# A change to a kernel

A Trainium2 kernel in Tile for eight cores. Each change is traced through the code before it is run; then its result is given, and at the end why.

## The inputs

From the reference program:

~~~python
D_MODEL = 1024
BATCH = 1
SEQ = 512
DEPTH = 2
CHUNK = 64
N_META = 16
WINDOW = 128
WINDOW_CHUNKS = WINDOW // CHUNK
HEAD_DIM = 64
ATTN_WIDTH = D_MODEL // 2
N_Q_HEADS = ATTN_WIDTH // HEAD_DIM
N_KV_HEADS = max(1, N_Q_HEADS // 4)
GQA_GROUP = N_Q_HEADS // N_KV_HEADS
KV_WIDTH = N_KV_HEADS * HEAD_DIM
ROPE_THETA = 10000.0
POOL_WIDTH = D_MODEL - ATTN_WIDTH
POOL_SIZES = (2, 4, 8, 16)
N_POOL_GROUPS = len(POOL_SIZES)
POOL_GROUP = POOL_WIDTH // N_POOL_GROUPS
IN_WIDTH = ATTN_WIDTH + 2 * KV_WIDTH + POOL_WIDTH
MIX_WIDTH = ATTN_WIDTH + POOL_WIDTH
D_FF = ((8 * D_MODEL // 3 + 127) // 128) * 128
CONV_WIDTH = 3
EPS = 1e-6
NEG_INF = -1e30
kernel_name = "hymba_swa_sink_pool_convffn"
_drawn_inputs = setup_float32
def setup_float32(seed: int = 0) -> dict:
    key = jax.random.key(0)
    ks = jax.random.split(key, 17)
    def nrm(k, shape, scale):
        return scale * jax.random.normal(k, shape, jnp.float32)
    return {
        "x": nrm(ks[0], (BATCH, SEQ, D_MODEL), 1.0),
        "meta_tokens": nrm(ks[1], (N_META, D_MODEL), 1.0),
        "attn_norm_g": 1.0 + nrm(ks[2], (DEPTH, D_MODEL), 0.02),
        "w_in": nrm(ks[3], (DEPTH, D_MODEL, IN_WIDTH), D_MODEL ** -0.5),
        "q_norm_g": 1.0 + nrm(ks[4], (DEPTH, HEAD_DIM), 0.02),
        "k_norm_g": 1.0 + nrm(ks[5], (DEPTH, HEAD_DIM), 0.02),
        "sinks": nrm(ks[6], (DEPTH, N_Q_HEADS), 0.5),
        "w_pool": nrm(ks[7], (DEPTH, N_POOL_GROUPS, POOL_GROUP, POOL_GROUP), POOL_GROUP ** -0.5),
        "pool_scale": 1.0 + nrm(ks[8], (DEPTH, POOL_WIDTH), 0.02),
        "w_out": nrm(ks[9], (DEPTH, MIX_WIDTH, D_MODEL), MIX_WIDTH ** -0.5),
        "ffn_norm_g": 1.0 + nrm(ks[10], (DEPTH, D_MODEL), 0.02),
        "w_gate": nrm(ks[11], (DEPTH, D_MODEL, D_FF), D_MODEL ** -0.5),
        "w_up": nrm(ks[12], (DEPTH, D_MODEL, D_FF), D_MODEL ** -0.5),
        "conv_w": nrm(ks[13], (DEPTH, CONV_WIDTH, D_FF), CONV_WIDTH ** -0.5),
        "conv_b": nrm(ks[14], (DEPTH, D_FF), 0.01),
        "w_down": nrm(ks[15], (DEPTH, D_FF, D_MODEL), D_FF ** -0.5),
    }
def setup_float32(seed=0):
    import zlib
    import numpy as np
    out = dict(_drawn_inputs(seed))
    spreads = {}
    factors = {'attn_norm_g': 3.397,
     'q_norm_g': 8.0,
     'k_norm_g': 8.0,
     'sinks': 8.0,
     'pool_scale': 3.806,
     'ffn_norm_g': 2.938,
     'conv_b': 8.0}
    for name, (base, spread) in spreads.items():
        noise = np.random.default_rng([zlib.crc32(name.encode()), seed]).standard_normal(out[name].shape)
        drawn = base * np.exp(spread * noise) if base else spread * noise
        out[name] = __import__('jax').numpy.asarray(drawn.astype(out[name].dtype))
    for name, factor in factors.items():
        out[name] = (out[name] * factor).astype(out[name].dtype)
    return out
def setup_inputs():
    return {k: jnp.asarray(v).astype(jnp.bfloat16) for k, v in setup_float32(0).items()}
~~~

## The kernel

This version passes the check below. Parts that the changes do not touch are left out, as marked.

~~~python
import numpy as np
import ml_dtypes
from concourse import mybir
import concourse.bass as bass
F32 = mybir.dt.float32
BF = mybir.dt.bfloat16
ACT = mybir.ActivationFunctionType
ALU = mybir.AluOpType
AX = mybir.AxisListType
G8 = [list(range(8))]
CORES = ("core_a", "core_b", "hbm")
DEPTH, D, T, OWN, META, HID = 2, 1024, 80, 64, 16, 352
# ... lines 13 to 21 left out
        "conv_w": (None, None, CORES),
        "conv_b": (None, CORES),
    }
def _tables():
    bf = ml_dtypes.bfloat16
    inv = 1.0 / (10000.0 ** (np.arange(0, 64, 2, dtype=np.float64) / 64))
# ... lines 28 to 35 stand in the diff
        sgn = np.where((np.arange(128) % 64) < 32, -1.0, 1.0)[:, None]
        rope[c, :, 0] = np.cos(ang)
        rope[c, :, 1] = np.sin(ang) * sgn
        for g, w in enumerate(POOLS):
            for t in range(T):
                p = pos[t]
                lo = max(0, p - w + 1)
                n = p - lo + 1
                for s in range(lo, p + 1):
                    if t >= 64:
                        amat[c, 64 + s, g, t] += 1.0 / n
                    elif s >= 16 + 64 * c:
                        amat[c, s - 16 - 64 * c, g, t] += 1.0 / n
# ... lines 49 to 53 left out
    perm = np.zeros((128, 128), np.float32)
    blk = np.zeros((128, 128), np.float32)
# ... lines 56 to 63 left out
    return sel.astype(bf), rope, amat.astype(bf), ahalo.astype(bf), mask.astype(bf), perm, blk.astype(bf), np.eye(128, dtype=np.float32)
def kernel(tc, ins, outs):
    nc = tc.nc
    out = outs[0]
    sel_t, rope_t, a_t, ah_t, mask_t, perm_t, blk_t, eye_t = [nc.inline_tensor(a, name=f"tab{i}") for i, a in enumerate(_tables())]
    eyeb_t = nc.inline_tensor(np.eye(128).astype(ml_dtypes.bfloat16), name="tabeyeb")
    import contextlib
    with contextlib.ExitStack() as es:
        cst = es.enter_context(tc.sbuf_pool(name="cst", bufs=1))
        wts = es.enter_context(tc.sbuf_pool(name="wts", bufs=1))
        wk = es.enter_context(tc.sbuf_pool(name="wk", bufs=2))
        wk1 = es.enter_context(tc.sbuf_pool(name="wk1", bufs=1))
        psp = es.enter_context(tc.psum_pool(name="psp", bufs=8))
        def ps(shape, dt=F32):
            n = 1
            for s in shape[1:]:
                n *= s
            full = psp.tile([128, 512], F32, name="ps")
            ap = full[:] if dt == F32 else full[:].bitcast(dt)
            ap = ap[0:shape[0], 0:n]
            if len(shape) == 3:
                ap = ap.rearrange("p (a b) -> p a b", b=shape[2])
            elif len(shape) == 4:
                ap = ap.rearrange("p (a b c) -> p a b c", b=shape[2], c=shape[3])
            return ap
        mm = nc.tensor.matmul
        V, S, P = nc.vector, nc.scalar, nc.gpsimd
# ... lines 91 to 93 left out
        def after(dma, gate):
            tc.add_manual_dep(dma.ins, gate.ins.name, SYNC, reason="load order")
        def bc(ap, shape):
            return ap.to_broadcast(shape)
        xt = cst.tile([T, D], BF, name="xt")
        eyeb = cst.tile([128, 128], BF, name="eyeb")
        stg = cst.tile([22, 128], BF, name="stg")
# ... lines 101 to 116 stand in the diff
                win=wts.tile([128, 8, 768], BF, name=f"win{l}"),
                wq=wts.tile([128, 8, 4, 2, 64], BF, name=f"wq{l}"),
                wout=wts.tile([128, 8, D], BF, name=f"wout{l}"),
                wpool=wts.tile([128, 4, 128], BF, name=f"wpool{l}"),
                wg=wts.tile([128, 8, HID], BF, name=f"wg{l}"),
                wu=wts.tile([128, 8, HID], BF, name=f"wu{l}"),
                wd=wts.tile([128, 3, D], BF, name=f"wd{l}"),
            ))
# ... lines 125 to 131 stand in the diff
        sel = cst.tile([8, 5, 128], BF, name="sel")
        def ld_kv(l, ks):
            src = ins["w_in"][l].rearrange("(k p) c -> p k c", p=128)
            return nc.sync.dma_start(out=W[l]["win"][:, ks, 0:256], in_=src[:, ks, 512:768])
        def ld_u(l, ks):
            src = ins["w_in"][l].rearrange("(k p) c -> p k c", p=128)
            return nc.sync.dma_start(out=W[l]["win"][:, ks, 256:768], in_=src[:, ks, 768:1280])
        QT = []
        def ld_q(l, ks):
            src = ins["w_in"][l].rearrange("(k p) c -> p k c", p=128)
# ... lines 142 to 145 left out
        def cp_q(l, half, eng):
            ks = slice(4 * half, 4 * half + 4)
            for a in range(2):
                dst = W[l]["wq"][:, ks, :, a, :]
                src = QT[2 * l + half][:, :, 256 * a:256 * a + 256].rearrange("p k (s d) -> p k s d", d=64)
                if eng is S:
                    S.activation(dst, src, ACT.Copy)
                else:
                    eng.tensor_copy(dst, src)
        def ld_wpool(l):
            return nc.sync.dma_start(out=W[l]["wpool"][:], in_=ins["w_pool"][l].rearrange("g c d -> c g d"))
        def ld_wout_hi(l):
            wo = ins["w_out"][l]
            return [nc.sync.dma_start(out=W[l]["wout"][:, k:k + 2, :], in_=wo[128 * k:128 * k + 256, :].rearrange("(k p) c -> p k c", p=128))
                    for k in (4, 6)]
        def ld_wout_lo(l):
            wo = ins["w_out"][l]
            return [nc.sync.dma_start(out=W[l]["wout"][64 * a:64 * a + 64, 0:4, :],
                                      in_=wo[256 * a:256 * a + 256, :].rearrange("(s d) c -> d s c", d=64)) for a in range(2)]
        def ld_gu(l):
            return [nc.sync.dma_start(out=W[l][n][:], in_=ins[s][l].rearrange("(k p) c -> p k c", p=128))
                    for n, s in (("wg", "w_gate"), ("wu", "w_up"))]
        def ld_d(l):
# ... lines 169 to 179 stand in the diff
        P.dma_start(out=sel[:], in_=sel_t[:, :, :])
        P.dma_start(out=mrow[:], in_=mask_t[bass.ds(pidP, 1)].rearrange("o p t -> (o p) t"))
        P.dma_start(out=amat[:], in_=a_t[bass.ds(pidP, 1)].rearrange("o p a t -> (o p) a t"))
        P.dma_start(out=ahal[:], in_=ah_t[bass.ds(pidP, 1)].rearrange("o p a t -> (o p) a t"))
        P.dma_start(out=stb[16:24, :], in_=ins["pool_scale"].rearrange("l (k p) -> (l k) p", p=128))
        P.dma_start(out=stb[0:16, :], in_=ins["ffn_norm_g"].rearrange("l (k p) -> (l k) p", p=128))
        for b in range(3):
            P.dma_start(out=stb[24 + 6 * b:30 + 6 * b, 0:HT[b]],
                        in_=ins["conv_w"].rearrange("l i h -> (l i) h")[:, 128 * b:128 * b + HT[b]])
            P.dma_start(out=stb[42 + 2 * b:44 + 2 * b, 0:HT[b]], in_=ins["conv_b"][:, 128 * b:128 * b + HT[b]])
        ld_u(0, K0)
        ld_u(0, K1)
        ld_wpool(0)
        ones = cst.tile([128, 128], BF, name="ones")
        V.memset(ones[:], 1.0)
        onesd = cst.tile([128, 128], BF, name="onesd")
        V.memset(onesd[:], 1.0 / 128)
        pm = cst.tile([128, T], BF, name="pm")
# ... lines 198 to 209 stand in the diff
            xp = ps([128, 4, T], BF)
            for k in range(4):
                kk = half * 4 + k
                nc.tensor.transpose(xp[:, k, :], xt[:, kk * 128:kk * 128 + 128], eyeb[0:T, 0:T])
            xps.append(xp)
        stp = ps([128, 22], BF)
        nc.tensor.transpose(stp, stg[:], eyeb[0:22, 0:22])
        vec = cst.tile([128, 22], F32, name="vec")
        V.tensor_copy(h[:, 0:4, :], xps[0])
        V.tensor_copy(vec[:], stp)
        S.activation(h[:, 4:8, :], xps[1], ACT.Copy)
        qg = cst.tile([128, 2], F32, name="qg")
        snt = cst.tile([8, 2], BF, name="snt")
        nsnk = cst.tile([128, 5, 2], F32, name="nsnk")
        vecb = cst.tile([128, 48], F32, name="vecb")
        def late_consts():
            V.tensor_scalar(qg[:], vec[:, 16:18], 0.125, None, op0=ALU.mult)
            V.tensor_copy(snt[:], vec[0:8, 20:22])
            snp = ps([128, 5, 2])
            for j in range(5):
                mm(snp[:, j, :], lhsT=sel[:, j, :], rhs=snt[:], start=True, stop=True)
            V.tensor_scalar(nsnk[:], snp, -1.0, None, op0=ALU.mult)
        def late_vecb():
# ... lines 233 to 243 stand in the diff
                V.tensor_tensor(lo[:, ks, :], hg[:, ks, :], hi[:, ks, :], ALU.subtract)
        def rms_tiles():
# ... lines 246 to 257 stand in the diff
            kp = ps([128, T])
            qp = ps([128, 4, T])
            ms = ps([128, T])
            mst = ps([T, 1])
            def kmm(src, k, first, end):
                mm(kp, lhsT=w["win"][:, k, 0:128], rhs=src[:, k, :], start=first, stop=end)
            def qmm(src, k, first, end):
# ... lines 265 to 284 stand in the diff
            S.activation(ks_[:], kp, ACT.Copy, scale=vec[:, 18 + l:19 + l])
            S.activation(sqk[:], kp, ACT.Square)
# ... lines 287 to 294 stand in the diff
            mm(msk, lhsT=blk[:], rhs=sqk[:], start=True, stop=False)
            mm(msk, lhsT=onesd[:], rhs=et[:], start=False, stop=True)
            fk = wk1.tile([128, T], F32, name="fk")
            S.activation(fk[:], msk, ACT.Ln)
# ... lines 299 to 346 stand in the diff
                iv = cc.remote_dma_broadcast_einops(vall[:, 1:9, :], vs[0:64, :], remote_sem=cc.sems[0], repeat="R p f -> S p R f")
                iu = cc.remote_dma_broadcast_einops(uall[:, 1:9, :], us[48:64, :], remote_sem=cc.sems[1], repeat="R p f -> S p R f")
                cc.wait_inc(cc.sems[2], ik, acquire=[kall[:]])
                cc.wait_inc(cc.sems[0], iv, acquire=[vall[:]])
                cc.wait_inc(cc.sems[1], iu, acquire=[uall[:]])
            if l == 0:
                d = ld_wout_hi(0)
                after(d[0], kfi)
                d = ld_wout_lo(0)
                after(d[0], usi)
# ... lines 357 to 391 stand in the diff
            expj(1)
            S.activation(df[:], df[:], ACT.Exp)
# ... lines 394 to 412 stand in the diff
            pt2 = ps([64, 4, 128], BF)
            pts = wk1.tile([T, 5, 128], BF, name="pts")
            pts2 = wk1.tile([64, 4, 128], BF, name="pts2")
# ... lines 416 to 457 stand in the diff
            for hf in range(2):
                ks = slice(4 * hf, 4 * hf + 4)
                V.tensor_tensor(h2[:, ks, :], h[:, ks, :], ops[hf], ALU.add)
                S.activation(sq2[:, ks, :], h2[:, ks, :], ACT.Square)
                for k in range(4 * hf, 4 * hf + 4):
                    mm(ms2, lhsT=ones[:], rhs=sq2[:, k, :], start=(k == 0), stop=(k == 7))
            for hf in range(2):
                ks = slice(4 * hf, 4 * hf + 4)
# ... lines 466 to 471 stand in the diff
            S.preload_act_table_set("gelu_and_others")
            xh = [wk1.tile([128, 4, 64], BF, name=f"xh{i}") for i in range(2)]
            xm = wk1.tile([128, 8, META], BF, name="xm")
            xall = [wk1.tile([128, 8, 256], BF, name=f"xall{i}") for i in range(2)]
            for i in range(2):
                V.tensor_tensor(xh[i][:], hg2[:, 4 * i:4 * i + 4, 0:64], bc(r2[:, 0:64].unsqueeze(1), [128, 4, 64]), ALU.mult)
            xmi = V.tensor_tensor(xm[:], hg2[:, :, 64:80], bc(r2[:, 64:80].unsqueeze(1), [128, 8, META]), ALU.mult)
            with tc.collective(replica_groups=G8, shared_outs=[xall[0][:], xall[1][:]], sems=2) as cc:
                inc = [cc.remote_dma_broadcast_einops(xall[i][:], xh[i][:].rearrange("p k t -> p (k t)"), remote_sem=cc.sems[i],
                                                      repeat="R p f -> S p R f") for i in range(2)]
                for i in range(2):
                    cc.wait_inc(cc.sems[i], inc[i], acquire=[xall[i][:]])
            if not last:
# ... lines 485 to 490 stand in the diff
                n = HT[j % 3]
                cs = slice(128 * (j % 3), 128 * (j % 3) + n)
                xv = xall[i][:].rearrange("p r (k t) -> p k r t", k=4)
                r = None
                for k in range(4):
                    r = mm(gps[j][0:n, :], lhsT=wt[:, 4 * i + k, cs], rhs=xv[:, k], start=(i == 0 and k == 0), stop=(i == 1 and k == 3))
                return r
            cw = lambda j, i: vecb[0:HT[j], 24 + 6 * j + 3 * l + i:25 + 6 * j + 3 * l + i]
            cb = lambda j: vecb[0:HT[j], 42 + 2 * j + l:43 + 2 * j + l]
            mps = ps([128, 6, META])
            for j in range(3 if last else 6):
                wt = w["wg"] if j < 3 else w["wu"]
                n = HT[j % 3]
# ... lines 504 to 509 stand in the diff
            for j in (1, 2):
                n = HT[j]
                for i in range(3):
                    V.tensor_scalar(dg[0:n, j - 1, i, 0:n], eyeb[0:n, 0:n], cw(j, i), None, op0=ALU.mult)
            hid = wk1.tile([128, 3, 528], BF, name="hid")
            if not last:
                cm = wk1.tile([128, 3, META], F32, name="cm")
                gm = wk1.tile([128, 3, META], F32, name="gm")
                for j in range(3):
                    n = HT[j]
                    V.tensor_scalar(cm[0:n, j, :], gat[0:n, j, 0:16], cw(j, 0), cb(j), op0=ALU.mult, op1=ALU.add)
                    V.scalar_tensor_tensor(cm[0:n, j, :], gat[0:n, j, 1:17], cw(j, 1), cm[0:n, j, :], op0=ALU.mult, op1=ALU.add)
                    V.scalar_tensor_tensor(cm[0:n, j, :], gat[0:n, j, 2:18], cw(j, 2), cm[0:n, j, :], op0=ALU.mult, op1=ALU.add)
                S.activation(gm[:, 0:2, :], cm[:, 0:2, :], ACT.Gelu)
                S.activation(gm[0:96, 2, :], cm[0:96, 2, :], ACT.Gelu)
                V.tensor_tensor(hid[:, 0:2, 0:16], gm[:, 0:2, :], mps[:, 3:5, :], ALU.mult)
                V.tensor_tensor(hid[0:96, 2, 0:16], gm[0:96, 2, :], mps[0:96, 5, :], ALU.mult)
                cp_q(1, 0, V)
            for j in range(6):
                gi = gmm(j, 0)
                if j == 1 and not last:
                    ym = wk1.tile([128, 8, META], BF, name="ym")
                    ymr = wk1.tile([128, 8, 128], BF, name="ymr")
                    ymp = ps([128, 8, META])
                    for m in range(8):
                        for jj in range(3):
# ... lines 536 to 541 stand in the diff
            c1 = wk1.tile([128, 512], F32, name="c1")
            cps = [None, None, None]
            def evac(j):
                S.activation(gat[0:HT[j], j, 18:530], gps[j][0:HT[j], :], ACT.Copy)
            def gelu(j):
                n = HT[j]
                ge[j] = wk.tile([128, 512], BF, name="ge")
                src = c1[0:n, :] if j == 0 else cps[j][0:n, :]
                S.activation(ge[j][0:n, :], src, ACT.Gelu, bias=cb(j))
            def pconv(j):
                n = HT[j]
                cps[j] = ps([128, 512])
# ... lines 554 to 579 left out
            PC = ((0, 4), (4, 6), (6, 8))
            ys = [wk1.tile([128, 8, b - a, 64], BF, name=f"ys{i}") for i, (a, b) in enumerate(PC)]
            yr = [wk1.tile([128, 8, 64 * (b - a)], BF, name=f"yr{i}") for i, (a, b) in enumerate(PC)]
# ... lines 583 to 589 left out
            def yev(m):
                i = [q for q, (a, b) in enumerate(PC) if a <= m < b][0]
                dst = ys[i][:, :, m - PC[i][0], :]
                src = yps[m].rearrange("p (s t) -> p s t", t=64)
                if m % 2 == 0:
                    S.activation(dst, src, ACT.Copy)
                else:
                    V.tensor_copy(dst, src)
            for m in range(4):
                dmm(m, (0,))
            for m in range(4):
                dmm(m, (1,))
            for m in range(4):
                dmm(m, (2,))
                yev(m)
# ... lines 605 to 669 stand in the diff
                        cc.wait_inc(cc.sems[i], inc[i], acquire=[oall[i][:]])
                ov = out[0].rearrange("(r p) (i f) -> i p r f", p=64, i=4)
                for i in range(4):
                    nc.sync.dma_start(out=ov[i], in_=oall[i][:])
~~~

## The check

Each version is built for the chip and then run in the instruction-level simulator with its race detector on. The run must end, and the outputs must be finite and agree with the reference within bounds. A version can fail by a data race, a semaphore race, a deadlock, NaN or inf, wrong values, a read of memory that it has not written, or a refusal by the build. The simulator fills memory that was never written with NaN and refuses most reads of bytes that still belong to an earlier tile. Tile gives a tile its slot at its first write; tiles of one tag take their slots in the order in which the code first writes them, while other ready work may be reordered; a deadlock over slots is found when the kernel is built.

## Change 1, to the kernel above

~~~diff
--- before.py
+++ after.py
@@ -28,8 +28,8 @@
     rope = np.zeros((8, 128, 2, T), np.float32)
     amat = np.zeros((8, T, 4, T), np.float32)
     ahalo = np.zeros((8, 16, 4, T), np.float32)
-    mask = np.zeros((8, 1, 64), np.float32)
-    mask[0] = -1e30
+    mask = np.zeros((8, 1, 144), np.float32)
+    mask[0, :, 80:] = -1e30
     for c in range(8):
         pos = np.concatenate([16 + 64 * c + np.arange(64), np.arange(16)])
         ang = pos[None, :] * inv[np.arange(128) % 32][:, None]
@@ -101,16 +101,14 @@
         stb = cst.tile([48, 128], BF, name="stb")
         V.memset(stg[:], 0.0)
         V.memset(stb[:], 0.0)
-        pidV = nc.vector.partition_id()
-        pidP = nc.gpsimd.partition_id()
+        S.preload_act_table_set("natural_log_exp_and_others")
+        S.dma_start(out=xt[64:80, :], in_=ins["meta_tokens"][:, :])
         S.dma_start(out=eyeb[:], in_=eyeb_t[:, :])
-        S.dma_start(out=xt[64:80, :], in_=ins["meta_tokens"][:, :])
         S.dma_start(out=stg[0:16, :], in_=ins["attn_norm_g"].rearrange("l (k p) -> (l k) p", p=128))
         for c in range(2):
-            S.dma_start(out=stg[16:18, 64 * c:64 * c + 64], in_=ins["q_norm_g"][:, :])
-            S.dma_start(out=stg[18:20, 64 * c:64 * c + 64], in_=ins["k_norm_g"][:, :])
-        S.dma_start(out=stg[20:22, 0:8], in_=ins["sinks"][:, :])
-        S.preload_act_table_set("natural_log_exp_and_others")
+            P.dma_start(out=stg[16:18, 64 * c:64 * c + 64], in_=ins["q_norm_g"][:, :])
+            P.dma_start(out=stg[18:20, 64 * c:64 * c + 64], in_=ins["k_norm_g"][:, :])
+        P.dma_start(out=stg[20:22, 0:8], in_=ins["sinks"][:, :])
         W = []
         for l in range(DEPTH):
             W.append(dict(
@@ -125,7 +123,7 @@
         rope = cst.tile([128, 2, T], F32, name="rope")
         amat = cst.tile([T, 4, T], BF, name="amat")
         ahal = cst.tile([16, 4, T], BF, name="ahal")
-        mrow = cst.tile([1, 64], BF, name="mrow")
+        mrow = cst.tile([1, 144], BF, name="mrow")
         perm = cst.tile([128, 128], F32, name="perm")
         blk = cst.tile([128, 128], BF, name="blk")
         eye = cst.tile([128, 128], F32, name="eye")
@@ -169,11 +167,12 @@
             return [nc.sync.dma_start(out=W[l]["wd"][:, 0:2, :], in_=ins["w_down"][l, 0:256, :].rearrange("(k p) c -> p k c", p=128)),
                     nc.sync.dma_start(out=W[l]["wd"][0:96, 2, :], in_=ins["w_down"][l, 256:352, :])]
         K0, K1 = slice(0, 4), slice(4, 8)
+        S.dma_start(out=perm[:], in_=perm_t[:, :])
+        S.dma_start(out=blk[:], in_=blk_t[:, :])
+        pidP = nc.gpsimd.partition_id()
         nc.sync.dma_start(out=xt[0:64, :], in_=ins["x"][0])
         ld_kv(0, K0)
         ld_q(0, K0)
-        nc.sync.dma_start(out=perm[:], in_=perm_t[:, :])
-        nc.sync.dma_start(out=blk[:], in_=blk_t[:, :])
         ld_kv(0, K1)
         ld_q(0, K1)
         P.dma_start(out=rope[:], in_=rope_t[bass.ds(pidP, 1)].rearrange("o p a t -> (o p) a t"))
@@ -198,12 +197,20 @@
         V.memset(pm[:], 0.0)
         gat = cst.tile([128, 3, 530], BF, name="gat")
         V.memset(gat[:, :, 0:2], 0.0)
+        wz = cst.tile([128, 512], BF, name="wz")
+        V.memset(wz[:], 0.0)
+        pidV = nc.vector.partition_id()
         kall = cst.tile([128, 9, 64], F32, name="kall")
         vall = cst.tile([64, 9, 128], BF, name="vall")
         uall = cst.tile([16, 9, 512], BF, name="uall")
         V.memset(kall[:, 0, :], 0.0)
         V.memset(vall[:, 0, :], 0.0)
         V.memset(uall[:, 0, :], 0.0)
+        def spin(n):
+            wp = ps([128, 512])
+            for i in range(n):
+                mm(wp, lhsT=wz[:, 0:128], rhs=wz[:], start=(i == 0), stop=(i == n - 1))
+        spin(6)
         h = wk.tile([128, 8, T], F32, name="h")
         xps = []
         for half in range(2):
@@ -233,11 +240,10 @@
             sbp = ps([128, 48], BF)
             nc.tensor.transpose(sbp, stb[:], eyeb[0:48, 0:48])
             V.tensor_copy(vecb[:], sbp)
-        def norm_in(h, l, hf, hg, hi, lo, sq, part):
-            ks = slice(4 * hf, 4 * hf + 4)
+        def norm_in(h, l, a, b, hg, hi, lo, sq, part):
+            ks = slice(a, b)
             if part == 0:
-                V.tensor_tensor(hg[:, ks, :], h[:, ks, :],
-                                bc(vec[:, 8 * l + 4 * hf:8 * l + 4 * hf + 4].unsqueeze(2), [128, 4, T]), ALU.mult)
+                V.tensor_tensor(hg[:, ks, :], h[:, ks, :], bc(vec[:, 8 * l + a:8 * l + b].unsqueeze(2), [128, b - a, T]), ALU.mult)
                 S.activation(hi[:, ks, :], hg[:, ks, :], ACT.Copy)
                 S.activation(sq[:, ks, :], h[:, ks, :], ACT.Square)
             else:
@@ -246,12 +252,11 @@
             return (wk1.tile([128, 8, T], F32, name="hg"), wk1.tile([128, 8, T], BF, name="hi"),
                     wk1.tile([128, 8, T], BF, name="lo"), wk1.tile([128, 8, T], BF, name="sq"))
         hg, hi, lo, sq = rms_tiles()
-        norm_in(h, 0, 0, hg, hi, lo, sq, 0)
-        norm_in(h, 0, 1, hg, hi, lo, sq, 0)
-        norm_in(h, 0, 0, hg, hi, lo, sq, 1)
-        norm_in(h, 0, 1, hg, hi, lo, sq, 1)
+        norm_in(h, 0, 0, 4, hg, hi, lo, sq, 0)
+        norm_in(h, 0, 4, 8, hg, hi, lo, sq, 0)
+        norm_in(h, 0, 0, 4, hg, hi, lo, sq, 1)
+        norm_in(h, 0, 4, 8, hg, hi, lo, sq, 1)
         cp_q(0, 0, V)
-        cp_q(0, 1, V)
         for l in range(DEPTH):
             w = W[l]
             last = l == DEPTH - 1
@@ -265,20 +270,36 @@
                 for s in range(4):
                     mm(qp[:, s, :], lhsT=w["wq"][:, k, s].rearrange("p a d -> p (a d)"), rhs=src[:, k, :],
                        start=(first and s == 0), stop=end, skip_group_check=True)
+            vp = ps([T, 128])
+            up = ps([T, 512])
+            def vmm(k):
+                mm(vp, lhsT=hi[:, k, :], rhs=w["win"][:, k, 128:256], start=(k == 0), stop=(k == 7))
+            def umm(k):
+                mm(up, lhsT=hi[:, k, :], rhs=w["win"][:, k, 256:768], start=(k == 0), stop=(k == 7))
             for k in range(4):
                 kmm(hi, k, k == 0, False)
+            for k in range(4):
+                if l == 1:
+                    qmm(hi, k, k == 0, False)
             if l == 1:
                 for k in range(4):
+                    vmm(k)
+                for k in range(4):
+                    umm(k)
+            for k in range(4):
+                kmm(lo, k, False, False)
+            for k in range(4):
+                if l == 0:
                     qmm(hi, k, k == 0, False)
+                qmm(lo, k, False, False)
             for k in range(4, 8):
                 kmm(hi, k, False, False)
-            for k in range(8):
+            for k in range(4, 8):
                 kmm(lo, k, False, k == 7)
             for k in range(8):
                 mm(ms, lhsT=ones[:], rhs=sq[:, k, :], start=(k == 0), stop=(k == 7))
-            if l == 0:
-                for k in range(4):
-                    qmm(hi, k, k == 0, False)
+            for k in range(8):
+                mm(mst, lhsT=sq[:, k, :], rhs=ones[:, 0:1], start=(k == 0), stop=(k == 7))
             et = wk1.tile([128, T], BF, name="et")
             ks_ = wk1.tile([128, T], F32, name="ks")
             sqk = wk1.tile([128, T], BF, name="sqk")
@@ -287,8 +308,6 @@
             V.tensor_scalar(et[:], ms, EPS / D, EPS * EPS, op0=ALU.mult, op1=ALU.add)
             for k in range(4, 8):
                 qmm(hi, k, False, False)
-            if l == 0:
-                late_consts()
             rok = ps([128, T])
             mm(rok, lhsT=perm[:], rhs=ks_[:], start=True, stop=True)
             msk = ps([128, T])
@@ -299,48 +318,60 @@
             S.activation(fk[:], fk[:], ACT.Exp, scale=-0.5)
             t1k = wk1.tile([128, T], F32, name="t1k")
             t2k = wk1.tile([128, T], F32, name="t2k")
-            kf = wk1.tile([128, T], F32, name="kf")
+            kf = wk1.tile([128, 144], F32, name="kf")
             V.tensor_tensor(t1k[:], ks_[:], rope[:, 0, :], ALU.mult)
+            if l == 0:
+                cp_q(0, 1, V)
             V.tensor_tensor(t2k[:], rok, rope[:, 1, :], ALU.mult)
             V.tensor_tensor(t1k[:], t1k[:], t2k[:], ALU.add)
-            kfi = V.tensor_tensor(kf[:], t1k[:], fk[:], ALU.mult)
-            for k in range(8):
+            kfi = V.tensor_tensor(kf[:, 0:80], t1k[:], fk[:], ALU.mult)
+            for k in range(4, 8):
                 qmm(lo, k, False, k == 7)
-            for k in range(8):
-                mm(mst, lhsT=sq[:, k, :], rhs=ones[:, 0:1], start=(k == 0), stop=(k == 7))
+            if l == 0:
+                late_consts()
+            qs = wk1.tile([128, 4, T], F32, name="qs")
+            sqq = wk1.tile([128, 4, T], BF, name="sqq")
+            for c in (slice(0, 2), slice(2, 4)):
+                S.activation(qs[:, c, :], qp[:, c, :], ACT.Copy, scale=qg[:, l:l + 1])
+            S.activation(sqq[:], qp, ACT.Square)
+            if l == 1:
+                for k in range(4, 8):
+                    vmm(k)
+            roq = ps([128, 4, T])
+            mm(roq[:, 0:2, :], lhsT=perm[:], rhs=qs[:, 0:2, :], start=True, stop=True)
+            msq = ps([128, 4, T])
+            mm(roq[:, 2:4, :], lhsT=perm[:], rhs=qs[:, 2:4, :], start=True, stop=True)
+            mm(msq, lhsT=blk[:], rhs=sqq[:], start=True, stop=False)
+            mm(msq, lhsT=onesd[:], rhs=bc(et[:].unsqueeze(1), [128, 4, T]), start=False, stop=True)
             rt = wk1.tile([T, 1], F32, name="rt")
             S.activation(rt[:], mst, ACT.Ln, bias=EPS, scale=1.0 / D)
             S.activation(rt[:], rt[:], ACT.Exp, scale=-0.5)
-            vp = ps([T, 128])
-            for k in range(8):
-                mm(vp, lhsT=hi[:, k, :], rhs=w["win"][:, k, 128:256], start=(k == 0), stop=(k == 7))
-            qs = wk1.tile([128, 4, T], F32, name="qs")
-            sqq = wk1.tile([128, 4, T], BF, name="sqq")
-            S.activation(qs[:], qp, ACT.Copy, scale=qg[:, l:l + 1])
-            S.activation(sqq[:], qp, ACT.Square)
-            roq = ps([128, 4, T])
-            mm(roq, lhsT=perm[:], rhs=qs[:], start=True, stop=True)
-            msq = ps([128, 4, T])
-            mm(msq, lhsT=blk[:], rhs=sqq[:], start=True, stop=False)
-            mm(msq, lhsT=onesd[:], rhs=bc(et[:].unsqueeze(1), [128, 4, T]), start=False, stop=True)
-            vs = wk1.tile([T, 128], BF, name="vs")
-            us = wk1.tile([T, 512], BF, name="us")
-            V.tensor_scalar(vs[:], vp, rt[:], None, op0=ALU.mult)
             t1 = wk1.tile([128, 4, T], F32, name="t1")
             t2 = wk1.tile([128, 4, T], F32, name="t2")
             fq = wk1.tile([128, 4, T], F32, name="fq")
             S.activation(fq[:], msq, ACT.Ln)
             S.activation(fq[:], fq[:], ACT.Exp, scale=-0.5)
             V.tensor_tensor(t1[:], qs[:], bc(rope[:, 0:1, :], [128, 4, T]), ALU.mult)
-            V.tensor_tensor(t2[:], roq, bc(rope[:, 1:2, :], [128, 4, T]), ALU.mult)
-            V.tensor_tensor(t1[:], t1[:], t2[:], ALU.add)
+            for c in (slice(0, 2), slice(2, 4)):
+                V.tensor_tensor(t2[:, c, :], roq[:, c, :], bc(rope[:, 1:2, :], [128, 2, T]), ALU.mult)
+            for c in (slice(0, 2), slice(2, 4)):
+                V.tensor_tensor(t1[:, c, :], t1[:, c, :], t2[:, c, :], ALU.add)
+            vs = wk1.tile([T, 128], BF, name="vs")
+            us = wk1.tile([T, 512], BF, name="us")
             qf = wk1.tile([128, 4, 64], F32, name="qf")
             qm = wk1.tile([128, 4, META], F32, name="qm")
             V.tensor_tensor(qf[:], t1[:, :, 0:64], fq[:, :, 0:64], ALU.mult)
             V.tensor_tensor(qm[:], t1[:, :, 64:80], fq[:, :, 64:80], ALU.mult)
-            up = ps([T, 512])
-            for k in range(8):
-                mm(up, lhsT=hi[:, k, :], rhs=w["win"][:, k, 256:768], start=(k == 0), stop=(k == 7))
+            if l == 0:
+                for k in range(8):
+                    vmm(k)
+            sc = [ps([128, 2, 144]) for _ in range(2)]
+            for a in range(2):
+                for pr in range(2):
+                    mm(sc[a][:, pr, :], lhsT=ones[0:1, :], rhs=mrow[:], start=(pr == 0), stop=False, skip_group_check=True)
+            for k in range(8 if l == 0 else 4):
+                umm(k + (0 if l == 0 else 4))
+            V.tensor_scalar(vs[:], vp, rt[:], None, op0=ALU.mult)
             usi = S.activation(us[:], up, ACT.Copy, scale=rt[:])
             with tc.collective(replica_groups=G8, shared_outs=[kall[:], vall[:], uall[:]], sems=3) as cc:
                 ik = cc.remote_dma_broadcast_einops(kall[:, 1:9, :], kf[:, 0:64], remote_sem=cc.sems[2], repeat="R p f -> S p R f")
@@ -357,35 +388,34 @@
                 ld_gu(0)
                 nc.sync.dma_start(out=eye[:], in_=eye_t[:, :])
                 ld_d(0)
-            kpr = wk1.tile([128, 64], F32, name="kpr")
+            else:
+                d = ld_gu(1)
+                after(d[0], usi)
+                ld_d(1)
             vpr = wk1.tile([64, 128], BF, name="vpr")
             upr = wk1.tile([16, 512], BF, name="upr")
-            V.tensor_copy(kpr[:], kall[:, bass.ds(pidV, 1), :].squeeze(1))
+            V.tensor_copy(kf[:, 80:144], kall[:, bass.ds(pidV, 1), :].squeeze(1))
+            P.tensor_copy(vpr[:], vall[:, bass.ds(pidP, 1), :].squeeze(1))
+            P.tensor_copy(upr[:], uall[:, bass.ds(pidP, 1), :].squeeze(1))
             negm = wk1.tile([128, 5], F32, name="negm")
-            sc = [ps([128, 2, 144]) for _ in range(2)]
             sm = ps([128, 16])
             for a in range(2):
                 A = slice(64 * a, 64 * a + 64)
                 for pr in range(2):
-                    mm(sc[a][:, pr, 0:80], lhsT=qf[A, 2 * pr:2 * pr + 2, :].rearrange("p s t -> p (s t)"), rhs=kf[A, :], start=True, stop=True)
+                    mm(sc[a][:, pr, :], lhsT=qf[A, 2 * pr:2 * pr + 2, :].rearrange("p s t -> p (s t)"), rhs=kf[A, :],
+                       start=False, stop=True, skip_group_check=True)
             for a in range(2):
                 A = slice(64 * a, 64 * a + 64)
                 mm(sm[A, :], lhsT=qm[A].rearrange("p s t -> p (s t)"), rhs=kf[A, 64:80], start=True, stop=True)
-            for a in range(2):
-                A = slice(64 * a, 64 * a + 64)
-                for pr in range(2):
-                    mm(sc[a][:, pr, 80:144], lhsT=qf[A, 2 * pr:2 * pr + 2, :].rearrange("p s t -> p (s t)"), rhs=kpr[A, :], start=True, stop=False)
-                    mm(sc[a][:, pr, 80:144], lhsT=ones[0:1, :], rhs=mrow[:], start=False, stop=True)
-            V.tensor_reduce(negm[:, 4:5], sm, AX.X, ALU.max, negate=True)
             nsk = nsnk[:, :, l]
             df = wk1.tile([128, 5], F32, name="df")
-            for a in range(2):
-                V.tensor_reduce(negm[:, 2 * a:2 * a + 2], sc[a], AX.X, ALU.max, negate=True)
-                cs = slice(0, 2) if a == 0 else slice(2, 5)
-                V.tensor_tensor(negm[:, cs], negm[:, cs], nsk[:, cs], ALU.min)
-            V.tensor_tensor(df[:], negm[:], nsk, ALU.subtract)
             pj = wk1.tile([128, 4, 144], BF, name="pj")
             den = wk1.tile([128, 5], F32, name="den")
+            GR = (slice(0, 2), slice(2, 4), slice(4, 5))
+            for a in range(3):
+                V.tensor_reduce(negm[:, GR[a]], sc[a] if a < 2 else sm, AX.X, ALU.max, negate=True)
+                V.tensor_tensor(negm[:, GR[a]], negm[:, GR[a]], nsk[:, GR[a]], ALU.min)
+            V.tensor_tensor(df[:], negm[:], nsk, ALU.subtract)
             def expj(j):
                 S.activation(pj[:, j, :], sc[j // 2][:, j % 2, :], ACT.Exp, bias=negm[:, j:j + 1], accum_out=den[:, j:j + 1])
             expj(0)
@@ -394,19 +424,19 @@
             expj(2)
             expj(3)
             S.activation(pm[:, 64:80], sm, ACT.Exp, bias=negm[:, 4:5], accum_out=den[:, 4:5])
-            V.tensor_copy(vpr[:], vall[:, bass.ds(pidV, 1), :].squeeze(1))
-            V.tensor_copy(upr[:], uall[:, bass.ds(pidV, 1), :].squeeze(1))
             if l == 0:
                 late_vecb()
             pp = ps([128, 4, T])
             for g in range(4):
-                mm(pp[:, g, :], lhsT=us[:, 128 * g:128 * g + 128], rhs=amat[:, g, :], start=True, stop=False)
-                mm(pp[:, g, :], lhsT=upr[:, 128 * g:128 * g + 128], rhs=ahal[:, g, :], start=False, stop=True)
+                mm(pp[:, g, :], lhsT=us[:, 128 * g:128 * g + 128], rhs=amat[:, g, :], start=(g == 0), stop=False, skip_group_check=True)
+            for g in range(4):
+                mm(pp[:, g, :], lhsT=upr[:, 128 * g:128 * g + 128], rhs=ahal[:, g, :], start=False, stop=True, skip_group_check=True)
             pds = wk1.tile([128, 4, T], BF, name="pds")
             V.tensor_copy(pds[:], pp)
             yp = ps([128, 4, T])
             for g in range(4):
                 mm(yp[:, g, :], lhsT=w["wpool"][:, g, :], rhs=pds[:, g, :], start=True, stop=True)
+            spin(2)
             mix = wk1.tile([128, 8, T], BF, name="mix")
             rcp = wk1.tile([128, 5], F32, name="rcp")
             pt = ps([T, 5, 128], BF)
@@ -416,42 +446,46 @@
             pmn = wk1.tile([128, T], BF, name="pmn")
             op = ps([128, 4, T])
             ops = [ps([128, 4, T]), ps([128, 4, T])]
+            def outp(hf, ks):
+                for k in ks:
+                    for m in range(4 * hf, 4 * hf + 4):
+                        mm(ops[hf][:, m % 4, :], lhsT=w["wout"][:, k, 128 * m:128 * m + 128], rhs=mix[:, k, :],
+                           start=(k == 4 and m % 4 == 0), stop=(k == 3), skip_group_check=True)
+            def pv(a):
+                A = slice(64 * a, 64 * a + 64)
+                mm(op[A, :, 0:64], lhsT=vs[:, A], rhs=pts[:, 2 * a:2 * a + 2, :], start=True, stop=False)
+                mm(op[A, :, 0:64], lhsT=vpr[:, A], rhs=pts2[:, 2 * a:2 * a + 2, :], start=False, stop=True)
             for a in range(2):
-                cs = slice(0, 2) if a == 0 else slice(2, 5)
+                cs = GR[a]
                 V.tensor_tensor(den[:, cs], den[:, cs], df[:, cs], ALU.add)
                 V.reciprocal(rcp[:, cs], den[:, cs])
                 for j in (2 * a, 2 * a + 1):
                     V.tensor_scalar(pj[:, j, :], pj[:, j, :], rcp[:, j:j + 1], None, op0=ALU.mult)
                     nc.tensor.transpose(pt[:, j, :], pj[:, j, 0:80], eyeb[:])
                     nc.tensor.transpose(pt2[:, j, :], pj[:, j, 80:144], eyeb[:])
+                if a == 1:
+                    V.tensor_tensor(den[:, 4:5], den[:, 4:5], df[:, 4:5], ALU.add)
+                    V.reciprocal(rcp[:, 4:5], den[:, 4:5])
+                    V.tensor_scalar(pmn[:], pm[:], rcp[:, 4:5], None, op0=ALU.mult)
+                    nc.tensor.transpose(pt[:, 4, :], pmn[:], eyeb[:])
+                V.tensor_copy(pts[:, 2 * a:2 * a + 2, :], pt[:, 2 * a:2 * a + 2, :])
+                S.activation(pts2[:, 2 * a:2 * a + 2, :], pt2[:, 2 * a:2 * a + 2, :], ACT.Copy)
                 if a == 0:
                     V.tensor_tensor(mix[:, 4:8, :], yp, bc(vecb[:, 16 + 4 * l:20 + 4 * l].unsqueeze(2), [128, 4, T]), ALU.mult)
-                    V.tensor_copy(pts[:, 0:2, :], pt[:, 0:2, :])
-                    S.activation(pts2[:, 0:2, :], pt2[:, 0:2, :], ACT.Copy)
-                    for k in (4, 5, 6, 7):
-                        for m in range(8):
-                            mm(ops[m // 4][:, m % 4, :], lhsT=w["wout"][:, k, 128 * m:128 * m + 128], rhs=mix[:, k, :],
-                               start=(k == 4 and m % 4 == 0), stop=False, skip_group_check=True)
+                    outp(0, (4, 5, 6, 7))
+                    pv(0)
                 else:
-                    V.tensor_scalar(pmn[:], pm[:], rcp[:, 4:5], None, op0=ALU.mult)
-                    nc.tensor.transpose(pt[:, 4, :], pmn[:], eyeb[:])
-                    V.tensor_copy(pts[:, 2:5, :], pt[:, 2:5, :])
-                    S.activation(pts2[:, 2:4, :], pt2[:, 2:4, :], ACT.Copy)
-            for a in range(2):
-                A = slice(64 * a, 64 * a + 64)
-                mm(op[A, :, 0:64], lhsT=vs[:, A], rhs=pts[:, 2 * a:2 * a + 2, :], start=True, stop=False)
-                mm(op[A, :, 0:64], lhsT=vpr[:, A], rhs=pts2[:, 2 * a:2 * a + 2, :], start=False, stop=True)
-                mm(op[A, :, 64:80], lhsT=vs[:, A], rhs=pts[:, 4, A], start=True, stop=True)
-                if a == 0:
-                    S.activation(mix[A, 0:4, :], op[A], ACT.Copy)
-                else:
-                    V.tensor_copy(mix[A, 0:4, :], op[A])
+                    S.activation(pts[:, 4, :], pt[:, 4, :], ACT.Copy)
+                    pv(1)
+                    for c in range(2):
+                        A = slice(64 * c, 64 * c + 64)
+                        mm(op[A, :, 64:80], lhsT=vs[:, A], rhs=pts[:, 4, A], start=True, stop=True)
+                    V.tensor_copy(mix[0:64, 0:4, :], op[0:64])
+                    S.activation(mix[64:128, 0:4, :], op[64:128], ACT.Copy)
+                    outp(1, (4, 5, 6, 7))
             h2 = wk1.tile([128, 8, T], F32, name="h2")
             for hf in range(2):
-                for k in range(4):
-                    for m in range(4 * hf, 4 * hf + 4):
-                        mm(ops[m // 4][:, m % 4, :], lhsT=w["wout"][:, k, 128 * m:128 * m + 128], rhs=mix[:, k, :],
-                           start=False, stop=(k == 3), skip_group_check=True)
+                outp(hf, (0, 1, 2, 3))
             sq2 = wk1.tile([128, 8, T], BF, name="sq2", tag="sq")
             hg2 = wk1.tile([128, 8, T], F32, name="hg2", tag="hg")
             ms2 = ps([128, T])
@@ -466,6 +500,7 @@
                 V.tensor_tensor(hg2[:, ks, :], h2[:, ks, :],
                                 bc(vecb[:, 8 * l + 4 * hf:8 * l + 4 * hf + 4].unsqueeze(2), [128, 4, T]), ALU.mult)
             h = h2
+            spin(4)
             r2 = wk1.tile([128, T], F32, name="r2")
             S.activation(r2[:], ms2, ACT.Ln, bias=EPS, scale=1.0 / D)
             S.activation(r2[:], r2[:], ACT.Exp, scale=-0.5)
@@ -485,6 +520,13 @@
                 d = ld_q(1, K0)
                 after(d, xmi)
                 ld_q(1, K1)
+                ld_kv(1, K0)
+                ld_kv(1, K1)
+                ld_u(1, K0)
+                ld_u(1, K1)
+                ld_wpool(1)
+                ld_wout_hi(1)
+                ld_wout_lo(1)
             gps = [ps([128, 512]) for _ in range(6)]
             def gmm(j, i):
                 wt = w["wg"] if j < 3 else w["wu"]
@@ -504,6 +546,13 @@
                 cs = slice(128 * (j % 3), 128 * (j % 3) + n)
                 for k in range(8):
                     mm(mps[0:n, j, :], lhsT=wt[:, k, cs], rhs=xm[:, k, :], start=(k == 0), stop=(k == 7))
+            if last:
+                hT = wts.tile([64, 8, 128], F32, name="hT", tag="wq0")
+                for hf in range(2):
+                    htp = ps([64, 4, 128])
+                    for m in range(4):
+                        mm(htp[:, m, :], lhsT=h[:, 4 * hf + m, 0:64], rhs=eye[:], start=True, stop=True)
+                    S.activation(hT[:, 4 * hf:4 * hf + 4, :], htp, ACT.Copy)
             S.activation(gat[:, 0:2, 2:18], mps[:, 0:2, :], ACT.Copy)
             S.activation(gat[0:96, 2, 2:18], mps[0:96, 2, :], ACT.Copy)
             dg = wk1.tile([128, 2, 3, 128], BF, name="dg")
@@ -536,6 +585,9 @@
                             n = HT[jj]
                             mm(ymp[:, m, :], lhsT=w["wd"][0:n, jj, 128 * m:128 * m + 128], rhs=hid[0:n, jj, 0:16], start=(jj == 0), stop=(jj == 2))
                     S.activation(ym[:], ymp, ACT.Copy)
+                    with tc.collective(replica_groups=G8, shared_outs=[ymr[:]], sems=1) as cc:
+                        im = cc.remote_dma_broadcast_einops(ymr[:], ym[:].rearrange("p m t -> p (m t)"), remote_sem=cc.sems[0], repeat="R p f -> S p R f")
+                        cc.wait_inc(cc.sems[0], im, acquire=[ymr[:]])
             for j in range(3):
                 gmm(j, 1)
             ge = [None] * 3
@@ -605,65 +657,46 @@
             for m in range(4, 8):
                 dmm(m, (0, 1, 2))
                 yev(m)
-            so = [y[:] for y in yr] + ([] if last else [ymr[:]])
+                if m == 6 and not last:
+                    h3 = wk.tile([128, 8, T], F32, name="h")
+                    smm = ps([128, 8, META])
+                    for r in range(8):
+                        mm(smm, lhsT=eyeb[:], rhs=ymr[:, r, :].rearrange("p (m t) -> p m t", t=META), start=(r == 0), stop=(r == 7))
+                    V.tensor_tensor(h3[:, :, 64:80], h[:, :, 64:80], smm, ALU.add)
+            spin(3)
+            so = [y[:] for y in yr]
             with tc.collective(replica_groups=G8, shared_outs=so, sems=len(so)) as cc:
                 inc = []
-                if not last:
-                    im = cc.remote_dma_broadcast_einops(ymr[:], ym[:].rearrange("p m t -> p (m t)"), remote_sem=cc.sems[3], repeat="R p f -> S p R f")
                 for i in range(3):
                     inc.append(cc.remote_dma_broadcast_einops(yr[i][:], ys[i][:].rearrange("p s m t -> p s (m t)"), remote_sem=cc.sems[i],
                                                               rearrange="R p S f -> S p R f"))
-                if not last:
-                    cc.wait_inc(cc.sems[3], im, acquire=[ymr[:]])
                 for i in range(3):
                     cc.wait_inc(cc.sems[i], inc[i], acquire=[yr[i][:]])
             if not last:
-                d = ld_kv(1, K0)
-                after(d, gi)
-                ld_kv(1, K1)
-                ld_u(1, K0)
-                ld_u(1, K1)
-                ld_wpool(1)
-                ld_wout_hi(1)
-                ld_wout_lo(1)
-                h3 = wk.tile([128, 8, T], F32, name="h")
-                smm = ps([128, 8, META])
-                for r in range(8):
-                    mm(smm, lhsT=eyeb[:], rhs=ymr[:, r, :].rearrange("p (m t) -> p m t", t=META), start=(r == 0), stop=(r == 7))
-                V.tensor_tensor(h3[:, :, 64:80], h[:, :, 64:80], smm, ALU.add)
                 hg, hi, lo, sq = rms_tiles()
                 for i in range(3):
                     a, b = PC[i]
                     sump = ps([128, b - a, 64])
                     for r in range(8):
                         mm(sump, lhsT=eyeb[:], rhs=yr[i][:, r, :].rearrange("p (m t) -> p m t", t=64), start=(r == 0), stop=(r == 7))
-                    hi3 = V.tensor_tensor(h3[:, a:b, 0:64], h[:, a:b, 0:64], sump, ALU.add)
-                    if i == 0:
-                        norm_in(h3, 1, 0, hg, hi, lo, sq, 0)
-                        norm_in(h3, 1, 0, hg, hi, lo, sq, 1)
-                d = ld_gu(1)
-                after(d[0], hi3)
-                ld_d(1)
+                    V.tensor_tensor(h3[:, a:b, 0:64], h[:, a:b, 0:64], sump, ALU.add)
+                    norm_in(h3, 1, a, b, hg, hi, lo, sq, 0)
+                    if i:
+                        norm_in(h3, 1, PC[i - 1][0], PC[i - 1][1], hg, hi, lo, sq, 1)
+                norm_in(h3, 1, 6, 8, hg, hi, lo, sq, 1)
                 h = h3
-                norm_in(h, 1, 1, hg, hi, lo, sq, 0)
-                norm_in(h, 1, 1, hg, hi, lo, sq, 1)
             else:
                 fin = [wk1.tile([64, 256], BF, name=f"fin{i}") for i in range(4)]
                 oall = [wk1.tile([64, 8, 256], BF, name=f"oall{i}", tag=t) for i, t in enumerate(("xall0", "xall1", "ys0", "hg"))]
                 fo = [ps([64, 4, 128]) for _ in range(2)]
-                for m in range(8):
-                    mm(fo[m // 4][:, m % 4, :], lhsT=h[:, m, 0:64], rhs=eye[:], start=(m % 4 == 0), stop=False, skip_group_check=True)
                 for i in range(3):
                     for m in range(*PC[i]):
                         c = 64 * (m - PC[i][0])
                         for r in range(8):
-                            mm(fo[m // 4][:, m % 4, :], lhsT=yr[i][:, r, c:c + 64], rhs=eyeb[:], start=False, stop=(r == 7), skip_group_check=True)
+                            mm(fo[m // 4][:, m % 4, :], lhsT=yr[i][:, r, c:c + 64], rhs=eyeb[:], start=(r == 0), stop=(r == 7))
                         if m % 2:
-                            dst, src = fin[m // 2][:], fo[m // 4][:, m % 4 - 1:m % 4 + 1, :].rearrange("p a b -> p (a b)")
-                            if m % 4 == 1:
-                                V.tensor_copy(dst, src)
-                            else:
-                                S.activation(dst, src, ACT.Copy)
+                            V.tensor_tensor(fin[m // 2][:].rearrange("p (a b) -> p a b", b=128), fo[m // 4][:, m % 4 - 1:m % 4 + 1, :],
+                                            hT[:, m - 1:m + 1, :], ALU.add)
                 with tc.collective(replica_groups=G8, shared_outs=[o[:] for o in oall], sems=4) as cc:
                     inc = [cc.remote_dma_broadcast_einops(oall[i][:], fin[i][:], remote_sem=cc.sems[i], repeat="R p f -> S p R f") for i in range(4)]
                     for i in range(4):
~~~

### Trace

1. The diff, in order.
   - `mask`/`mrow` widen from 64 to 144, with -1e30 only in columns 80 to 143 of core 0.
   - Loads move between queues, and `pidP`/`pidV` are computed later.
   - `wz` and `spin` add dummy matmuls.
   - `norm_in` takes bounds a, b.
   - `cp_q(0, 1, V)` leaves the prologue and reappears inside the layer loop.
   - The k, q, v and u matmuls are reordered, with `vmm`/`umm`.
   - `kf` becomes [128,144] and absorbs `kpr`.
   - `sc` is seeded with the mask by matmul.
   - `vpr`/`upr` are copied on GpSimd.
   - `pp` splits its accumulation, and the softmax and output projection are regrouped.
   - `hT` takes the tag `wq0`.
   - The `ymr` exchange gets its own collective, with `smm` at m == 6.
   - Layer 1 loads move earlier, and the final sum uses `hT`.

2. Mask and process ids. `mask[0, :, 80:]` covers 64 columns, matching the previous-chunk keys at `kf[:, 80:144]`. `pidP` is assigned before `P.dma_start(out=rope[:]...` and `pidV` before the `kall` copy, so both exist at first use.

3. `spin`. The operands are `wz` [128,128] and [128,512] in bf16, and the output is one bank of 512 fp32. `V.memset(wz[:], 0.0)` precedes the first call. The output is never read, so its values do not matter.

4. `norm_in`. The calls (0,4) and (4,8) cover the eight blocks. In layer 1 the pieces are 0–4, 4–6 and 6–8, with `lo` parts for pieces 0 and 1 issued one trip later and `norm_in(h3, 1, 6, 8, ..., 1)` closing the last. The gain slice has b - a columns, matching `[128, b - a, T]`. Nothing is missing.

5. `cp_q` placement. `cp_q(l, half, eng)` writes `W[l]["wq"][:, ks, :, a, :]` with `ks = slice(4 * half, 4 * half + 4)`. Before the loop only `cp_q(0, 0, V)` remains, so blocks 0–3 of `wq0` are written and blocks 4–7 are not. The question is which statement first reads blocks 4–7 in layer 0.

6. Layer 0 in code order.
   - `kmm(hi, 0..3)` and `kmm(lo, 0..3)` read `win`.
   - The next loop runs `qmm(hi, k, k == 0, False)` and `qmm(lo, k, False, False)` for k = 0..3. These read `wq[:, 0..3]`, which are written.
   - Then come `kmm` for 4..7, the `ms` and `mst` sums, and the `ks_`, `sqk` and `et` operations.
   - The context of the following hunk still holds `for k in range(4, 8): qmm(hi, k, False, False)`. It has no `l` condition.
   - With k = 4, s = 0 its stationary operand is `w["wq"][:, 4, 0].rearrange("p a d -> p (a d)")`, 128 columns of block 4.

   Only afterwards come `rok`, `msk`, `fk`, `t1k` and the added `if l == 0: cp_q(0, 1, V)`. So the first reads of blocks 4–7 stand before their only writer.

7. Can scheduling rescue this? Tile derives dependencies from the order in which the code touches the bytes. The read in `qmm(hi, 4..7)` comes first, so the later `cp_q(0, 1, V)` becomes a write that must wait for those reads. The copy cannot move ahead of the matmul, and no edge makes the matmul wait for the copy. Sixteen matmuls (k = 4..7, s = 0..3) read unwritten bytes on every core and every schedule. Since `wq0` is laid out [128, 8, 4, 2, 64] in bf16, blocks 4–7 are the upper 4096 bytes of each partition of its 8192. `cp_q(0, 0, V)` has given the tile its slot, so the access is addressable.

8. Could another statement have written them? `W[0]["wq"]` appears as a destination only in `cp_q`. `ld_q` fills `QT`; its body is partly left out, but it feeds `cp_q` through `QT[2 * l + half]`, and the parent version needed `cp_q(0, 1, V)` for exactly these blocks. The `qmm(lo, k, False, k == 7)` loop for 4..7 follows the copy and is sound. The hi loop is not. The read bytes hold the simulator's NaN fill.

9. Accumulation flags in `qp`, apart from contents. In layer 0 the first write is hi, k = 0, s = 0 with start. The Trainium skill's PSUM page says that the first start clears the bits of the whole bank over the written quadrants, and that later columns with clear bits overwrite. s = 1..3 therefore begin clean.

10. `sc` seeding. [128,2,144] is 288 columns in one bank. pr = 0 has start and pr = 1 does not, so pr = 1 overwrites on cleared bits. The score matmuls use `start=False` and add. `kf[A, :]` has 144 columns, filled by `kfi` (0–79) and the `kall` copy (80–143). Consistent.

11. `pp`. Only g = 0 starts, and the other groups use disjoint columns of the bank. The second loop adds the halo without clearing anything. Sound by the same rule.

12. Slots in code order. In layer 1 at `rok` the live tiles are `qp`, `vp`, `up`, `mst` and `rok`, since `kp` and `ms` have had their readers. `msk` makes six. In layer 0, `sc` takes two banks beside `vp` and `up`. Around the projection, `yp`, `pt`, `pt2`, `ops` and `op` make six. The count stays within eight, so no slot cycle appears.

13. GpSimd copies. `vpr`, `upr`, `vall` and `uall` are SBUF tiles, so the rule that GpSimd cannot reach PSUM is not touched.

14. `hT`. Its size is 8·128·4 = 4096 bytes, under `wq0`'s 8192. The last reader of `wq0` is layer 0's `qmm`, long before. The transpose matmuls have fp32 operands on both sides, and each half fills one bank.

15. `ymr` collective. Its send follows `ym` and its receive precedes `smm`. It needs nothing from the later `yr` exchange, so the cores do not wait in a circle here. The `dmm` internals are left out and do not bear on this.

16. Weighing. The reordered accumulations, banks and exchanges hold in the printed lines. The one certain fault is the layer 0 `qmm(hi, 4..7)` loop ahead of `cp_q(0, 1, V)`. It is met early, in layer 0, before any attention score, and does not depend on the schedule. The forecast is a read of never-written SBUF. If the simulator reports only the resulting values, the same fault would show as NaN.

Verdict before the run: it reads memory that it has not written, or goes out of bounds (chance of passing: 3 in 100).

### Result

The version read memory that it had not written, or went out of bounds.

~~~text
concourse.bass_interp.WorkerFailure: Worker process crashed during simulation: 1 (exit code 1), 2 (exit code 1), 3 (exit code 1), 4 (exit code 1), 5 (exit code 1), 6 (exit code 1), 7 (exit code 1), 8 (exit code 1)
Worker 1 raised RuntimeError: Attempt to read data for sbuf tensor wq0_127 (id: 11) accessed memory that's uninitialized
(The other workers' errors are in this exception's `raised`, and on stderr.)
~~~

## Trying a fix

Steps 5 to 7 found it: `wq0_127` in the message is `W[0]["wq"]`, whose blocks 4 to 7 `qmm(hi, 4..7)` reads before `cp_q(0, 1, V)`. The copy must precede that loop; after `et` it stays out of the prologue and keeps the matmul order.

~~~diff
--- before.py
+++ after.py
@@ -307,4 +307,6 @@
             S.activation(sqk[:], kp, ACT.Square)
             V.tensor_scalar(et[:], ms, EPS / D, EPS * EPS, op0=ALU.mult, op1=ALU.add)
+            if l == 0:
+                cp_q(0, 1, V)
             for k in range(4, 8):
                 qmm(hi, k, False, False)
@@ -321,6 +323,4 @@
             kf = wk1.tile([128, 144], F32, name="kf")
             V.tensor_tensor(t1k[:], ks_[:], rope[:, 0, :], ALU.mult)
-            if l == 0:
-                cp_q(0, 1, V)
             V.tensor_tensor(t2k[:], rok, rope[:, 1, :], ALU.mult)
             V.tensor_tensor(t1k[:], t1k[:], t2k[:], ALU.add)
~~~

Both copies of `cp_q(0, 1, V)` now stand before the first reads of blocks 4 to 7, so each matmul waits for its bytes. The patch adds no tile, bank or semaphore, and `ld_q(0, K1)` is issued earlier. The risk is a second fault that the early stop hid, in the softmax, the separate `ymr` exchange, `hT` or a left-out line. The printed lines show none, so passing is likely. Chance of passing: 86 in 100.

The patched version passed the check.

The run confirms that no read of unwritten memory is left in the simulator; the patched version was not run on a chip. The patch cures the fault, since the writer now precedes the layer 0 hi loop. It gives up the change's place for the copy behind `t1k`, so the copy now stands ahead of it in the code. Moving the layer 0 hi loop below the copy would be another place to mend.

## Why change 1 failed

The deciding rule comes from the language's dependency tracking: edges follow the order in which accesses are written, so a later copy waits for earlier reads and those reads wait for no copy. In the kernel before change 1, the prologue's `cp_q(0, 1, V)` came ahead of these reads.

A chip would be harmed: the matmuls would load whatever SBUF held as half of the layer 0 query weights, and the code gives them no later correction.

The trace in hindsight. Steps 5 to 8 decided it, and they hold.

Step 1 is false in part at "Layer 1 loads move earlier": `ld_gu(1)` and `ld_d(1)` move later, from the end of layer 0 to layer 1 behind `usi`. The verdict did not rest on this.

Step 12 gave a partial slot count, and step 15 rested partly on left-out lines. The patched version keeps those parts of the code, so its pass shows no slot deadlock and no stuck exchange in the simulator.

To carry over. When a producing copy is moved later in a Tile kernel, list, under each loop condition, every read that needs the bytes it writes and check that none now stands earlier in the code than the copy.
